# A change to a kernel

A Trainium2 kernel in raw Bass. Each change is traced through the code before it is run; then its result is given, and at the end why.

## The inputs

From the reference program:

~~~python
D_MODEL = 1024
BATCH = 1
SEQ = 256
DEPTH = 2
N_MIXERS = 2
N_LRU_LAYERS = (DEPTH + 1) // 2
N_POOL_LAYERS = DEPTH // 2
D_FF = 11 * D_MODEL // 4
D_RNN = 5 * D_MODEL // 4
LRU_HEADS = 16
LRU_HEAD_DIM = D_RNN // LRU_HEADS
CONV_WIDTH = 4
LRU_C = 8.0
POOL_WINDOWS = (2, 4, 8, 16)
POOL_GROUPS = len(POOL_WINDOWS)
POOL_GROUP_DIM = D_MODEL // POOL_GROUPS
PLE_DIM = 256
RMS_EPS = 1e-6
DA_HEADS = 4
DA_QK_DIM = 64
DA_V_DIM = 2 * DA_QK_DIM
DA_QK_WIDTH = DA_HEADS * 2 * DA_QK_DIM
DA_WIDTH = DA_HEADS * DA_V_DIM
ROPE_THETA = 500000.0
ROT_DIM = DA_QK_DIM // 4
Q_BLOCK = 128
HG_HEADS = 4
HG_K_DIM = 128
HG_V_DIM = 128
HG_K_WIDTH = HG_HEADS * HG_K_DIM
HG_V_WIDTH = HG_HEADS * HG_V_DIM
HG_CHUNK = 64
FFN_HIDDEN = -(-8 * D_MODEL // (3 * 256)) * 256
NORM_EPS = 1e-6
IN_SIZES = (DA_QK_WIDTH, DA_QK_WIDTH, DA_WIDTH,
            HG_K_WIDTH, HG_K_WIDTH, HG_K_WIDTH, HG_V_WIDTH, HG_V_WIDTH,
            D_MODEL, D_MODEL)
IN_WIDTH = sum(IN_SIZES)
def setup_inputs(seed=0):
    out = dict(first_inputs(seed))
    for name, value in second_inputs(seed + 1).items():
        if name != "x":
            out[name + "_2"] = value
    return out
def setup_inputs(seed=0):
    import zlib
    import numpy as np
    out = dict(_drawn_inputs(seed))
    spreads = {}
    factors = {'lru_b_a': 24.319,
     'lru_b_x': 8.0,
     'da_norm_2': 4.692,
     'hg_norm_2': 7.232,
     'ffn_norm_2': 2.906,
     'final_norm_2': 8.271}
    for name, (base, spread) in spreads.items():
        noise = np.random.default_rng([zlib.crc32(name.encode()), seed]).standard_normal(out[name].shape)
        drawn = base * np.exp(spread * noise) if base else spread * noise
        out[name] = __import__('jax').numpy.asarray(drawn.astype(out[name].dtype))
    for name, factor in factors.items():
        out[name] = (out[name] * factor).astype(out[name].dtype)
    return out
~~~

## The kernel

This version passes the check below. Parts that the changes do not touch are left out, as marked.

~~~python
from contextlib import ExitStack
import numpy as np
import concourse.bass as bass
from concourse import mybir
F32 = mybir.dt.float32
F32R = mybir.dt.float32r
I32 = mybir.dt.int32
U8 = mybir.dt.uint8
ALU = mybir.AluOpType
ACT = mybir.ActivationFunctionType
AX_X = mybir.AxisListType.X
P = 128
S = 256
T = S // P
D = 1024
KT = D // P
F = 2816
R = 1280
RT = R // P
HD = 80
# ... lines 21 to 23 left out
FC = 256
CH = F // FC
RAW = 3
RING = 3
AHEAD = 2
HEADS = 4
# ... lines 30 to 49 left out
POOL_M, POOL_B, POOL_S = 4096, 6144, 7168
Z, Q_B, V_B, A_QK, A_V, G_B, GATE_A, GATE_B = 2048, 4096, 5120, 6144, 8192, 9216, 10240, 12288
# ... lines 52 to 58 left out
SCRATCH = 22784
assert BAND + 2 * 2 * GT * 384 <= SCRATCH
def head_pieces():
    out = []
    for head in range(8):
        row = 0
        while row < HD:
            at = head * HD + row
# ... lines 67 to 70 left out
def build(nc, a, out):
    ctx = ExitStack()
    def sb(name, shape, dt=F32):
        return ctx.enter_context(nc.sbuf_tensor(name, shape, dt))
    def sem(name):
        return ctx.enter_context(nc.semaphore(name))
    with ctx:
# ... lines 78 to 81 left out
        xT = sb("xT", [P, RT, 2, S], F32R)
        xTh, xTl = xT[:, :, 0, :], xT[:, :, 1, :]
# ... lines 84 to 87 left out
        ident = sb("ident", [P, P])
        level_mask = sb("level_mask", [P, len(LEVELS), P], U8)
        scr = sb("scr", [P, SCRATCH])
        stat = sb("stat", [P, 132])
        rrow = sb("rrow", [P, S])
        conv_w = sb("conv_w", [P, 4, RT])
        lru_c = sb("lru_c", [P, 4, RT])
# ... lines 95 to 97 left out
        pos_i = sb("pos_i", [P, T], I32)
        rope = sb("rope", [P, 8, T, ROT])
        one_row = sb("one_row", [P, P])
        lbt = sb("lbt", [P, 12, 2, HEADS])
        psA = ctx.enter_context(nc.psum_tensor("psA", [P, 4, 512], F32))
        psD = ctx.enter_context(nc.psum_tensor("psD", [P, 4, 512], F32))
# ... lines 104 to 118 left out
        hi_ready, lo_ready, block_used = sem("hi_ready"), sem("lo_ready"), sem("block_used")
# ... lines 120 to 124 left out
        param_loaded, param_turned = sem("param_loaded"), sem("param_turned")
# ... lines 126 to 132 left out
        first_hi, first_lo = sem("first_hi"), sem("first_lo")
        turned, xTh_ready, xT_ready = sem("turned"), sem("xTh_ready"), sem("xT_ready")
# ... lines 135 to 170 left out
        for i in range(2):
            plan += [("norm", a["ffn1_norm"][i]), ("ffn", a["ffn1_w_gate"][i], a["ffn1_w_up"][i], a["ffn1_w_down"][i], 0.5)]
            plan += [("norm", a["mix_norm"][i]), ("lru",)] if i == 0 else [("pool", a["mix_norm"][i])]
            plan += [("norm", a["ffn2_norm"][i]), ("ffn", a["ffn2_w_gate"][i], a["ffn2_w_up"][i], a["ffn2_w_down"][i], 0.5)]
            plan += [("ple", a["ple_norm"][i], i)]
        for l in range(2):
            plan += [("renorm", a["attn_norm_2"][0], a["final_norm"])] if l == 0 else [("norm", a["attn_norm_2"][1])]
            plan += [("mix", l)]
            plan += [("norm", a["ffn_norm_2"][l]), ("ffn", a["w_gate_2"][l], a["w_up_2"][l], a["w_down_2"][l], 1.0)]
# ... lines 180 to 186 stand in the diff
        RENORM = [s[0] for s in plan if s[0] in ("norm", "renorm", "pool", "ple")].index("renorm")
        gains.append(a["final_norm"])
        row_gains = [s[-1] for s in plan if s[0] in ("renorm", "rescale")]
        BY_ROWS = [(0, 0), (0, 1), (1, 0), (1, 1)]
        BY_COLUMNS = [(0, 0), (1, 0), (0, 1), (1, 1)]
# ... lines 192 to 198 stand in the diff
        PROJ += [(16 + j, 16) for j in range(4)] + [(20 + j, 20) for j in range(4)]
        NP, NL = len(PROJ), len(LEVELS)
        UNITS = 2 * T
# ... lines 202 to 209 left out
        def _(sp):
# ... lines 211 to 217 left out
            def load(n_at, n, src):
                if isinstance(n_at, int):
                    if n_at == 0:
                        return
                    if n_at >= RAW + 2:
                        sp.wait_ge(lo_ready, n_at - RAW + 1)
                else:
                    sp.wait_ge(lo_ready, n_at - (RAW - 1))
                sp.dma_start(dst(n, src), src).then_inc(early_landed[n - RAW] if n in (RAW, RAW + 1) else raw_landed[n % RAW], 16)
            for stage, nxt in zip(plan, plan[1:] + [("end",)]):
                kind = stage[0]
                if kind == "ffn":
# ... lines 230 to 233 left out
                    with sp.Fori(0, (CH - 3) // 2) as j:
                        for e in range(2):
                            up = wg[:, bass.ds((2 * j + (e + 2)) * FC, FC)], wu[:, bass.ds((2 * j + (e + 2)) * FC, FC)]
                            down = wd[bass.ds((2 * j + (e + 1)) * FC, FC), :]
                            for b, src in enumerate([x.rearrange("(k p) f -> p k f", p=P) for x in (*up, down)]):
# ... lines 239 to 253 left out
                if kind == "ple":
# ... lines 255 to 267 left out
            sp.dma_start(out[0, P:2 * P, 512:D], h[:, 1, 512:D]).then_inc(stored, 16)
            sp.wait_ge(stored, 16 * 3)
        @block.gpsimd
# ... lines 271 to 285 stand in the diff
            for m, w in enumerate((a["lru_w_a"][0], a["lru_w_x"][0])):
                for head, row, tile, part, cnt in head_pieces():
                    col = head * HD - (tile - 1) * P
                    for g in range(2):
                        pool.dma_start(band[part:part + cnt, m, g, tile, col:col + HD],
                                       w[8 * g + head, row:row + cnt, :]).then_inc(band_loaded, 16)
            if row_gains:
                pool.dma_start(gain[:], row_gains[0].rearrange("(o d) -> o d", o=1).broadcast_to([P, D])).then_inc(gain_loaded, 16)
            rescaled = updates = 0
            for stage, nxt in zip(plan, plan[1:] + [("end",)]):
                kind = stage[0]
                if kind == "renorm":
                    pool.wait_ge(gain_loaded, 16 * (rescaled + 1))
                    for i, (t, c) in enumerate(BY_COLUMNS):
                        pool.wait_ge(h_ready, 2 * T * updates + i + 1)
# ... lines 301 to 306 left out
                if kind == "pool":
                    pool.wait_ge(pool_loaded, 48)
                    pool.tensor_tensor(view(POOL_B, D), view(POOL_B, D), view(POOL_S, D), ALU.mult).then_inc(rows_biased, 1)
                if kind in ("ffn", "lru", "pool", "ple", "mix", "renorm", "rescale"):
                    updates += 1
                if kind == "lru":
                    pool.wait_ge(h_ready, 2 * T * (updates + 1))
                    pool.dma_start(view(POOL_M, T, 4, S), a["c_pool"]).then_inc(pool_loaded, 16)
                    pool.dma_start(view(POOL_B, D), a["pool_b"].broadcast_to([P, D])).then_inc(pool_loaded, 16)
                    pool.dma_start(view(POOL_S, D), a["pool_scale"].broadcast_to([P, D])).then_inc(pool_loaded, 16)
                if kind == "lru" or kind == "ple" and stage[2] == 0:
                    i = 0 if kind == "lru" else 1
                    pool.wait_ge(h_ready, 2 * T * (updates + 1))
                    pool.dma_start(view(PTOK, T, S), a["p"][i].rearrange("b (t p) d -> p (b t) d", p=P)).then_inc(p_loaded, 16)
                if kind == "lru" or kind == "mix" and stage[1] == 0:
                    l = 0 if kind == "lru" else 1
                    pool.wait_ge(h_ready, 2 * T * (updates + 1))
                    pool.dma_start(view(NRM_DA, 512), a["da_norm_2"][l].rearrange("(o d) -> o d", o=1).broadcast_to([P, 512])).then_inc(mix_loaded, 16)
                    pool.dma_start(view(NRM_HG, 512), a["hg_norm_2"][l].rearrange("(o d) -> o d", o=1).broadcast_to([P, 512])).then_inc(mix_loaded, 16)
                    pool.dma_start(view(LAM, 256), a["da_lambda_2"][l].rearrange("(o i) d -> o (i d)", o=1).broadcast_to([P, 256])).then_inc(mix_loaded, 16)
        def rows_of(ps, t, c, k0=0, k1=4):
            return (ps[:, 0:P * (k1 - k0)].rearrange("p (k s) -> p k s", k=k1 - k0),
                    (slice(4 * c + k0, 4 * c + k1), slice(t * P, (t + 1) * P)))
        norm_pieces = [rows_of(psA[:, 0, :], 0, 0), rows_of(psA[:, 2, :], 1, 0), rows_of(psD[:, 0, :], 0, 1),
                       rows_of(psA[:, 3, :], 1, 1, 0, 2), rows_of(psA[:, 2, :], 1, 1, 2, 4)]
        ple_pieces = [rows_of(psD[:, 2 * t + c, :], t, c) for t, c in BY_COLUMNS]
        merge_pieces = [rows_of(psA[:, 2 * t + c, :], t, c) for t, c in BY_ROWS]
        pool_pieces = [(psA[:, q, :].rearrange("p (k s) -> p k s", k=2), (slice(2 * q, 2 * q + 2), slice(0, S))) for q in range(4)]
        def ple_piece():
            return psA[:, 1, :].rearrange("p (k s) -> p k s", k=2), (slice(8, 10), slice(0, S))
        rec_pieces = [(psD[:, c, :].rearrange("p (k s) -> p k s", k=2), (slice(4 + 2 * c, 6 + 2 * c), slice(0, S))) for c in range(2)]
        att_pieces = [(psA[:, 2 + c, :].rearrange("p (k s) -> p k s", k=2), c) for c in range(2)]
# ... lines 339 to 344 left out
        def span(v):
            return v.rearrange("p a b -> p (a b)")
        @block.scalar
        def _(act):
            st = {"split": 0, "norm": 0, "updates": 0, "piece": 0, "ffn": 0, "step": 0, "rows": 0, "turned": 0, "gate": None, "gain": 0, "rstd": 0, "renorm": 0}
            def step(ins):
                ins.then_inc(act_step, 1)
                st["step"] += 1
            def settle():
                act.wait_ge(act_step, st["step"])
            def split(n_at, n):
# ... lines 356 to 367 left out
                act.activation(hi[:, n % RING, :], raw_of(n), ACT.Copy).then_inc(hi_ready, 1)
            def split_first():
                cs = slice(BW // 2, BW)
                act.wait_ge(raw_landed[0], 16)
                act.activation(hi[:, 0, cs], raw[:, 0, cs], ACT.Copy).then_inc(hi_ready, 1)
# ... lines 373 to 379 left out
            def piece(src, to, turns=True, nth=None):
# ... lines 381 to 392 left out
            def norm_rows(parts, n_next, early=None):
                gate, st["gate"] = st["gate"], None
                if gate:
                    gate(0, 0)
                    gate(1, 0)
                elif not early:
                    split_through(n_next)
                piece(*parts[0], nth=st["gain"])
                if gate:
                    gate(0, 1)
                piece(*parts[1], nth=st["gain"])
                if gate:
                    gate(1, 1)
                piece(*parts[2], nth=st["gain"])
                if early:
                    early()
                for part in parts[3:]:
                    piece(*part, nth=st["gain"])
                st["gain"] += 1
            def norm_stats(late=False):
                k = st["norm"]
                st["norm"] = k + 1
                act.activation(col(SPARE), eps[:, 1:2], ACT.Sqrt)
                for t in range(T):
                    for c in range(2):
                        if late:
                            act.wait_ge(h_ready, 2 * T * (st["updates"] - st["renorm"] + 1))
                        else:
                            act.wait_ge(h_ready, 2 * T * st["updates"] + 2 * t + c + 1)
# ... lines 422 to 428 left out
                if late:
                    st["rstd"] += 1
                if late and st["renorm"]:
# ... lines 432 to 435 left out
                            act.wait_ge(ssq2_ready, 2)
                        act.activation(squares[:, c, :], xn[:, t, half_of[c]], ACT.Square, accum_out=col(SSQ2 + 2 * t + c)).then_inc(ssq2_ready, 1)
                    act.wait_ge(sum2_ready, 1)
# ... lines 439 to 445 stand in the diff
            def constants(part):
                if part == 0:
                    act.wait_ge(cpos_exp, 1)
# ... lines 449 to 453 left out
                if part == 2:
                    act.wait_ge(lb_in, 1)
                    act.activation(lbt[:, 6, :, :], lbt[:, 2, :, :], ACT.Sigmoid, scale=-1.0).then_inc(lb_out, 1)
                if part == 3:
                    act.activation(lbt[:, 4, :, :], lbt[:, 3, :, :], ACT.Exp, scale=-1.0).then_inc(lb_out, 1)
                if part == 4:
                    act.wait_ge(lb_out, 2)
                    act.activation(lbt[:, 5, :, :], lbt[:, 4, :, :], ACT.Ln, bias=eps[:, 1:2]).then_inc(lb_out, 1)
            for stage, nxt in zip(plan, plan[1:] + [("end",)]):
                kind = stage[0]
                if kind in ("norm", "renorm"):
                    norm_rows(norm_pieces, n + 1, split_first if n == 0 else None)
                    if kind == "renorm":
                        st["renorm"] = 1
                        st["updates"] += 1
                if kind == "rescale":
                    norm_stats()
                    act.wait_ge(hg_ready, 2 * T + 1)
# ... lines 472 to 475 left out
                    st["updates"] += 1
                if kind == "pool":
                    norm_stats()
                    split_through(n + 1)
                    for part in pool_pieces:
                        piece(*part, nth=st["gain"])
# ... lines 482 to 484 left out
                    st["updates"] += 1
                if kind == "ffn":
                    def gate_half(used):
                        act.wait_ge(block_used, used)
                        act.activation(gate_l, psA[:, 0:2, S:2 * S], ACT.Copy).then_inc(gate_l_ready, 1)
                    def up_half(used):
                        act.wait_ge(block_used, used)
                        act.activation(up_l, psA[:, 2:4, S:2 * S], ACT.Copy).then_inc(up_l_ready, 1)
# ... lines 493 to 495 left out
                    def prod_high(c_at, c):
                        act.wait_ge(prod_ready, c_at + 1)
                        act.activation(span(prod_hi[:, c % 2]), prod[:, c % 2, :], ACT.Copy).then_inc(prod_hi_ready, 1)
                    c0 = st["ffn"] * CH
# ... lines 500 to 549 left out
                if kind == "lru":
# ... lines 551 to 553 left out
                    def recurrent_gates(g):
                        for ft in range(g * GT, (g + 1) * GT):
                            act.wait_ge(gates_done, ft + 1)
                            act.activation(r[:, ft, :], psD[:, ft % 4, 0:S], ACT.Sigmoid, bias=lru_c[:, 1, ft:ft + 1]).then_inc(gates_ready, 1)
                            act.activation(ig[:, ft, :], psD[:, ft % 4, S:2 * S], ACT.Sigmoid, bias=lru_c[:, 2, ft:ft + 1]).then_inc(gates_ready, 1)
# ... lines 559 to 626 left out
                if kind == "mix":
# ... lines 628 to 678 left out
                    for i, (c, first) in enumerate(PROJ):
# ... lines 680 to 684 left out
                        if i in (10, 11):
                            e = i - 10
                            act.wait_ge(qk_turned, 2 * l + e + 1)
                            act.activation(view(QK_T + 1024 * e, 1024), span(psA[:, 2:4, :]), ACT.Copy).then_inc(qkT_ready, 1)
# ... lines 689 to 720 left out
                        if i >= QUERY:
# ... lines 722 to 725 left out
                            at, wide, fn = {AQ: (A_QK, 512, ACT.Copy), AK: (A_QK + 1024, 512, ACT.Copy), AV: (A_V, 512, ACT.Copy),
# ... lines 727 to 739 left out
                    act.activation(tmp2[:, 0:T * 512], span(psD[:, 0:2, :]), ACT.Square).then_inc(rec_square, 1)
# ... lines 741 to 757 left out
        def _(dve):
            st = {"split": 0, "norm": 0, "updates": 0, "piece": 0, "ffn": 0, "step": 0, "rows": 0, "update": None, "early": 2, "gain": 0, "rescaled": 0, "updated": 0, "renorm": 0, "between": None}
            def step(ins):
                ins.then_inc(dve_step, 1)
                st["step"] += 1
            def settle():
                dve.wait_ge(dve_step, st["step"])
            def split(n_at, n):
                dve.wait_ge(hi_ready, n_at if n_at is not None else n + 1)
                dve.tensor_tensor(lo[:, n % RING, :], raw_of(n), hi[:, n % RING, :].bitcast(F32), ALU.subtract).then_inc(lo_ready, 1)
# ... lines 768 to 773 left out
            def split_first(c):
                cs = slice(c * BW // 2, (c + 1) * BW // 2)
                dve.wait_ge((first_hi, hi_ready)[c], 1)
                dve.tensor_tensor(lo[:, 0, cs], raw[:, 0, cs], hi[:, 0, cs].bitcast(F32), ALU.subtract).then_inc((first_lo, lo_ready)[c], 1)
                st["split"] = c
            def first_high():
                cs = slice(0, BW // 2)
                dve.wait_ge(first_landed, 16)
                dve.tensor_copy(hi[:, 0, cs], raw[:, 0, cs]).then_inc(first_hi, 1)
            def piece(src, to, nth=None):
                st["piece"] += 1
                dve.wait_ge(xTh_ready, st["piece"])
# ... lines 786 to 792 left out
                last.then_inc(xT_ready, 1)
            def inverse_root(count, width, mean, root, v, inv, t_):
                at = lambda c: stat[:, c:c + width]
# ... lines 796 to 828 left out
            def norm_pieces_of(parts, early=None):
                update = st["update"]
                st["norm"] += 1
                st["updated"] = 0
                update(0, 0).then_inc(h_ready, 1)
                update(1, 0).then_inc(h_ready, 1)
                if st["between"] is not None:
                    split_through(st["between"])
                    st["between"] = None
                if early:
                    take_gains(0)
                    first_high()
                piece(*parts[0], nth=st["gain"])
                update(0, 1).then_inc(h_ready, 1)
                piece(*parts[1], nth=st["gain"])
                if early:
                    early(0)
                update(1, 1).then_inc(h_ready, 1)
                piece(*parts[2], nth=st["gain"])
                if early:
                    early(1)
                for part in parts[3:]:
                    piece(*part, nth=st["gain"])
                st["gain"] += 1
# ... lines 853 to 882 left out
            def take_row():
                st["row"] = st.get("row", 0) + 1
                dve.wait_ge(row_done, st["row"])
                dve.tensor_copy(rrow[:], psD[:, 0, 0:S]).then_inc(row_ready, 1)
                dve.wait_ge(row_ready, st["row"])
# ... lines 888 to 903 left out
            def diagonal_of(t):
                dve.wait_ge(ident_loaded, 16)
                return dve.tensor_scalar(turner[:, t, :], ident[:], col(RSTD + t), None, ALU.mult)
# ... lines 907 to 909 left out
            def head_norm(src, nth, root_ready, nrm, factor, to):
# ... lines 911 to 917 left out
                gains_ = scr[:, nrm:nrm + 512].unsqueeze(1).broadcast_to([P, T, 512])
                return dve.scalar_tensor_tensor(rows_, rows_, factor, gains_, ALU.mult, ALU.mult)
            dve.memset(eps[:, 0:1], EPS).then_inc(eps_ready, 1)
            dve.memset(eps[:, 1:2], 1.0).then_inc(eps_ready, 1)
            step(dve.memset(one_row[:], 1.0))
# ... lines 923 to 929 stand in the diff
                    dve.wait_ge(consts_loaded, 16 * CONSTS)
                    step(dve.tensor_copy(level_mask[:], level_words))
                    step(dve.tensor_tensor(lbt[:, 2], lbt[:, 1], lbt[:, 0], ALU.subtract))
                    settle()
                    dve.scalar_tensor_tensor(lbt[:, 3], lbt[:, 2], -1.0, lbt[:, 2], ALU.mult, ALU.max).then_inc(lb_in, 1)
# ... lines 935 to 949 left out
                    step(dve.tensor_scalar(cpos[:, 0, :], lru_c[:, 3, :], -1.0, 0.0, ALU.mult, ALU.max))
# ... lines 951 to 955 left out
                if part == 2:
                    step(dve.tensor_copy(stat[:, 10:12], pos_i[:]))
# ... lines 958 to 983 left out
                if part == 3:
                    dve.wait_ge(lb_out, 3)
                    step(dve.scalar_tensor_tensor(lbt[:, 7], lbt[:, 2], 0.0, lbt[:, 5], ALU.min, ALU.subtract))
                    step(dve.tensor_scalar(lbt[:, 8], lbt[:, 2], -1.0, 0.0, ALU.mult, ALU.min))
                    settle()
                    step(dve.tensor_tensor(lbt[:, 9], lbt[:, 8], lbt[:, 5], ALU.subtract))
                    settle()
                    step(dve.tensor_tensor(lbt[:, 10], lbt[:, 9], lbt[:, 7], ALU.subtract))
# ... lines 992 to 994 left out
                return dve.memset(col(SPARE + 1 + 2 * t + c), 0.0)
            st["update"] = loaded
            n = 0
            for stage, nxt in zip(plan, plan[1:] + [("end",)]):
                kind = stage[0]
                if kind in ("norm", "renorm"):
                    norm_pieces_of(norm_pieces, split_first if n == 0 else None)
                    if kind == "renorm":
                        st["renorm"] = 1
                        st["rescaled"] += 1
                        st["updates"] += 1
                if kind == "rescale":
                    update = st["update"]
                    st["norm"] += 1
# ... lines 1009 to 1019 left out
                    dve.wait_ge(ssq_ready, 2 * T * st["norm"] - 2)
# ... lines 1021 to 1024 left out
                    dve.wait_ge(ssq_ready, 2 * T * st["norm"])
                    rescaled(1, 1).then_inc(row_scaled, 1)
                    st["updates"] += 1
                if kind == "pool":
# ... lines 1029 to 1034 left out
                    def biased(t, c):
                        dve.wait_ge(h_ready, 2 * T * st["updates"] + 2 * t + c + 1)
                        dve.wait_ge(rows_biased, 1)
                        dve.tensor_tensor(xn[:, t, half_of[c]], h[:, t, half_of[c]], view(POOL_B, D)[:, half_of[c]], ALU.add).then_inc(row_biased, 1)
# ... lines 1039 to 1061 left out
                if kind == "ffn":
                    both = lambda v: v.rearrange("p (f s) -> p f s", s=S)
                    def gate_sum(c_at, c):
                        dve.wait_ge(gate_l_ready, c_at + 1)
                        dve.tensor_tensor(both(sil[:, c % 2, :]), psA[:, 0:2, 0:S], gate_l, ALU.add).then_inc(gate_summed, 1)
                    def scaled_gate(c_at, c):
                        dve.wait_ge(gate_summed, c_at + 1)
                        v, row = by_row(sil[:, c % 2, :])
                        dve.tensor_tensor(v, v, row, ALU.mult).then_inc(z_ready, 1)
                    def up_sum(c_at, c):
                        dve.wait_ge(up_l_ready, c_at + 1)
                        dve.tensor_tensor(up[:, c % 2], psA[:, 2:4, 0:S], up_l, ALU.add).then_inc(up_summed, 1)
                    def gated(c_at, c):
                        dve.wait_ge(silu_ready, c_at + 1)
                        dve.wait_ge(up_summed, c_at + 1)
                        dve.tensor_tensor(prod[:, c % 2, :], sil[:, c % 2, :], span(up[:, c % 2]), ALU.mult).then_inc(prod_ready, 1)
                        dve.wait_ge(prod_hi_ready, c_at + 1)
                        dve.tensor_tensor(span(prod_lo[:, c % 2]), prod[:, c % 2, :], span(prod_hi[:, c % 2]).bitcast(F32), ALU.subtract).then_inc(prod_lo_ready, 1)
# ... lines 1080 to 1140 left out
                if kind == "lru":
# ... lines 1142 to 1150 left out
                    def rows_in(i):
                        ps, row = by_row(psA[:, i % 4, :])
                        if i < half:
                            dve.tensor_tensor(xb[:, 2 * i:2 * i + 2, 3:S + 3], ps, row, ALU.mult).then_inc(xb_ready, 1)
                        else:
                            i2 = 2 * (i - half)
                            dve.tensor_tensor(gelu[:, i2:i2 + 2, :], ps, row, ALU.mult).then_inc(gate_in, 1)
# ... lines 1158 to 1244 left out
                if kind == "mix":
# ... lines 1246 to 1252 left out
                    def take_forget(i):
                        dve.wait_ge(block_used, n)
                        ds = slice(512 * i, 512 * (i + 1))
                        ps, row = by_row(psA[:, proj_bank(i), :])
                        dve.tensor_tensor(z2[:, ds].rearrange("p (f s) -> p f s", s=S), ps, row, ALU.mult).then_inc(forget_evac, 1)
# ... lines 1258 to 1261 left out
                    def take_query(i):
                        dve.wait_ge(block_used, n)
                        ps, row = by_row(psA[:, proj_bank(i), :])
                        dve.tensor_tensor(view(Q_B + 512 * (i - FORGET), 2, S), ps, row, ALU.mult).then_inc(query_evac, 1)
# ... lines 1266 to 1454 left out
                    for part in rec_pieces:
                        piece(*part)
# ... lines 1457 to 1461 left out
                    for t in range(T):
                        step(dve.scalar_tensor_tensor(mrg[:, t, :], ga[:, t, :], 1.0, span(psA[:, 2 * t:2 * t + 2, :]), ALU.add, ALU.mult))
                    split_through(n)
                    for t in range(T):
                        for c in range(2):
# ... lines 1467 to 1470 left out
                            if (t, c) == (1, 0):
                                piece(*merge_pieces[0])
                    piece(*merge_pieces[1])
                    piece(*merge_pieces[2])
                    split_through(n + 1)
                    piece(*merge_pieces[3])
# ... lines 1477 to 1480 left out
                    def mixed(t, c, n=n, columns=by_columns(nxt)):
                        summed(t, c, n, columns)
                        return dve.scalar_tensor_tensor(h[:, t, half_of[c]], psD[:, 2 * t + c, :], 0.5, h[:, t, half_of[c]], ALU.mult, ALU.add)
                    st["update"], st["early"] = mixed, 3
# ... lines 1485 to 1491 stand in the diff
                def high(f, k0, k1, begin=True):
                    for k in range(k0, k1):
                        for x in (xTh, xTl):
                            pe.matmul(to[:, f * S:(f + 1) * S], w_hi[:, k, f * P:(f + 1) * P], x[:, k, :],
                                      start=(begin and f == 0 and k == 0 and x is xTh), stop=False)
                def low(f, k0, k1, begin=False):
                    for k in range(k0, k1):
                        last = pe.matmul(to[:, f * S:(f + 1) * S], w_lo[:, k, f * P:(f + 1) * P], xTh[:, k, :],
                                         start=(begin and f == 0 and k == 0), stop=(f == 1 and k == KT - 1))
                    return last
                if fresh:
# ... lines 1503 to 1519 stand in the diff
                    high(1, 0, KT)
                    pe.wait_ge(lo_ready, n_at)
                    low(0, 0, KT)
                    last = low(1, 0, KT)
                last.then_inc(block_used, 1)
            def feature_pairs(n_at, n, bank, fresh=False):
                w_hi = hi[:, n % RING, :].rearrange("p (k f) -> p k f", f=FC)
                w_lo = lo[:, n % RING, :].rearrange("p (k f) -> p k f", f=FC)
                def high(f, k0, k1, begin=True):
                    for k in range(k0, k1):
                        if k == 0 and not begin:
                            for e in range(2):
                                pe.matmul(psA[:, bank + f, e * S:(e + 1) * S], w_hi[:, k, f * P:(f + 1) * P], xT[:, k, e, :], start=False, stop=False)
                            continue
                        pe.matmul(psA[:, bank + f, :], w_hi[:, k, f * P:(f + 1) * P], xT[:, k].rearrange("p e s -> p (e s)"),
                                  start=(k == 0), stop=False)
                def low(f, k0, k1, begin=False):
                    for k in range(k0, k1):
                        last = pe.matmul(psA[:, bank + f, 0:S], w_lo[:, k, f * P:(f + 1) * P], xTh[:, k, :],
                                         start=(begin and k == 0), stop=(k == KT - 1))
                    return last
                if fresh and n:
# ... lines 1542 to 1567 stand in the diff
                    pe.wait_ge(hi_ready, n_at)
                    high(0, 0, KT)
                    high(1, 0, KT)
                    pe.wait_ge(lo_ready, n_at)
                    low(0, 0, KT)
                    last = low(1, 0, KT)
                last.then_inc(block_used, 1)
            def tokens(n_at, n, to):
                w_hi = hi[:, n % RING, :].rearrange("p (k f) -> p k f", f=FC)
                w_lo = lo[:, n % RING, :].rearrange("p (k f) -> p k f", f=FC)
                pe.wait_ge(hi_ready, n_at)
                for t in range(T):
                    for k in range(KT):
                        for x in (xTh, xTl):
                            pe.matmul(to[:, t * FC:(t + 1) * FC], x[:, k, t * P:(t + 1) * P], w_hi[:, k, :],
                                      start=(t == 0 and k == 0 and x is xTh), stop=False)
                pe.wait_ge(lo_ready, n_at)
                for t in range(T):
                    for k in range(KT):
                        last = pe.matmul(to[:, t * FC:(t + 1) * FC], xTh[:, k, t * P:(t + 1) * P], w_lo[:, k, :],
                                         start=False, stop=(t == 1 and k == KT - 1))
                last.then_inc(block_used, 1)
            def share(n, x_hi, x_lo, to, t, cs, first, final, terms=(0, 1, 2)):
                w_hi = hi[:, n % RING, :].rearrange("p (k f) -> p k f", f=D)
                w_lo = lo[:, n % RING, :].rearrange("p (k f) -> p k f", f=D)
                ts = slice(t * P, (t + 1) * P)
                for k in range(2):
                    for e in terms:
                        x, w = ((x_hi, w_hi), (x_lo, w_hi), (x_hi, w_lo))[e]
# ... lines 1597 to 1600 left out
            def contract(n_at, n, x_hi, x_lo, to, first=False, final=False):
                pe.wait_ge(hi_ready, n_at)
                for t in range(T):
                    share(n, x_hi, x_lo, to, t, (0, 1), first, False, (0, 1))
                pe.wait_ge(lo_ready, n_at)
# ... lines 1606 to 1608 left out
            def contract_last(n, x, y, to, first=False, y_ready_at=None, nxt=None, late=False):
                if nxt and by_columns(nxt):
                    st["turns"] = turns_of(nxt, 2 * T * (st["updates"] + 1))
                    if late:
                        pe.wait_ge(hi_ready, n + 1)
                        for t, c in ((0, 0), (1, 0), (0, 1)):
                            share(n, *x, to, t, (c,), first, False, (0, 1))
                        pe.wait_ge(lo_ready, n + 1)
# ... lines 1617 to 1620 left out
                    pe.wait_ge(lo_ready, n + 2)
                    if y_ready_at is not None:
# ... lines 1623 to 1625 left out
                    if late:
                        share(n, *x, to, 1, (1,), first, False).then_inc(block_used, 1)
                    st["turns"](0)
# ... lines 1629 to 1635 stand in the diff
                share(n, *x, to, 1, (0,), first, False)
                pe.wait_ge(lo_ready, n + 2)
                if y_ready_at is not None:
# ... lines 1639 to 1643 left out
            def xT_rows(k):
                return xTh[:, k:k + 2], xTl[:, k:k + 2]
            def xT_pieces(k):
                st["piece"] += k
                pe.wait_ge(xT_ready, st["piece"])
            def xTh_pieces(k):
                pe.wait_ge(xTh_ready, st["piece"] + k)
            def turn(to, rows_, k, t):
                return pe.transpose(to, rows_[:, t, k * P:(k + 1) * P], ident[:])
            def turns_of(nxt, ready):
                parts = ple_pieces if nxt[0] == "ple" else norm_pieces
                def turns(i):
                    if ready is None:
                        pe.wait_ge(x_loaded[i], 16)
                    else:
                        pe.wait_ge(h_ready, ready + i + 1)
                    for ps, (ks, ts) in parts[i:] if i == 3 else parts[i:i + 1]:
# ... lines 1661 to 1663 left out
                return turns
            def row_of_scales():
                st["norm"] += 1
                pe.wait_ge(turner_ready, T * st["norm"])
# ... lines 1668 to 1670 left out
            def turn_gains(i):
# ... lines 1672 to 1676 left out
                pe.transpose(psD[:, 3, 0:rows_in.shape[0]], rows_in, ident[0:rows_in.shape[0], 0:rows_in.shape[0]]).then_inc(gains_turned, 1)
# ... lines 1678 to 1684 left out
            for stage, nxt in zip(plan, plan[1:] + [("end",)]):
                kind = stage[0]
                if kind == "norm" and n == 0:
                    turn_gains(0)
                    st["turns"] = turns_of(stage, None)
                    st["turns"](0)
                    st["turns"](1)
                    warm(6)
                    st["turns"](2)
                if kind == "pool":
                    windows = view(POOL_M, T, 4, S)
                    st["norm"] += 1
                    for t in range(T):
                        pe.wait_ge(h_ready, 2 * T * st["updates"] + 2 * (t + 1))
                        pe.wait_ge(turner_ready, T * (st["norm"] - 1) + t + 1)
                        for k in range(KT):
                            to = psA[:, k // 2, (k % 2) * S + t * P:(k % 2 + 1) * S]
# ... lines 1702 to 1705 left out
                    pe.wait_ge(lo_ready, n + 1)
                    w_hi, w_lo = (v[:, n % RING, :].rearrange("p (k f) -> p k f", f=FC) for v in (hi, lo))
                    st["turns"] = turns_of(nxt, 2 * T * (st["updates"] + 1))
# ... lines 1709 to 1723 stand in the diff
                    def down(n_at, n, c_at, c, first=False):
                        pe.wait_ge(prod_lo_ready, c_at)
                        contract(n_at, n, prod_hi[:, c % 2], prod_lo[:, c % 2], psD, first)
                    def gates(n_at, n, c_at, fresh=False):
                        pe.wait_ge(gate_summed, c_at)
                        feature_pairs(n_at, n, 0, fresh)
                    def ups(n_at, n, c_at):
                        pe.wait_ge(up_summed, c_at)
# ... lines 1732 to 1739 stand in the diff
                    if st["ffn"] == 0:
                        turn_gains(1)
                    ups(n + 4, n + 3, c0 + 1)
                    if st["ffn"] == 0:
# ... lines 1744 to 1755 left out
                    if nxt[0] == "ple":
                        pe.wait_ge(gate_summed, c0 + CH)
                        pe.wait_ge(p_loaded, 16 * (nxt[2] + 1))
                        for t in range(T):
                            for k in range(2):
                                last = turn(psA[:, 1, k * S + t * P:k * S + (t + 1) * P], view(PTOK, T, S), k, t)
                        last.then_inc(turned, 1)
                    x, y = ((prod_hi[:, c % 2], prod_lo[:, c % 2]) for c in (CH - 2, CH - 1))
                    contract_last(n + 2, x, y, psD, y_ready_at=c0 + CH, nxt=nxt)
                    n += 4
                    st["ffn"] += 1
                if kind == "lru":
                    half = R // FC
                    band, xc = view(BAND, 2, 2, GT, 384), view(L_XC, RT, S)
# ... lines 1770 to 1803 left out
                if kind == "ple":
                    xT_pieces(1)
                    pe.wait_ge(lo_ready, n + 1)
                    share(n, *xT_rows(KT), psA, 0, (0, 1), True, True)
                    st["turns"](3)
                    share(n, *xT_rows(KT), psA, 1, (0, 1), True, True).then_inc(block_used, 1)
# ... lines 1810 to 1818 left out
                if kind == "mix":
# ... lines 1820 to 1824 left out
                    def pair(i):
                        k0 = (NL + 1) * l
                        pe.wait_ge(scaled_ready, k0 + i + 2)
                        if i < 0:
                            pe.wait_ge(query_evac, 2 * l + 2)
                        if i >= 0:
                            pe.wait_ge(pair_taken, k0 + i + 1)
# ... lines 1832 to 1922 left out
                    pe.wait_ge(lo_ready, n + 1)
# ... lines 1924 to 1930 left out
                    share(n, prod_hi[:, 1], prod_lo[:, 1], psA, 1, (0, 1), False, True).then_inc(block_used, 1)
# ... lines 1932 to 1944 left out
                    pe.wait_ge(lo_ready, n + 1)
# ... lines 1946 to 1991 left out
~~~

## The check

Each version is built for the chip and then run in the instruction-level simulator with its race detector on. The run must end, and the outputs must be finite and agree with the reference within bounds. A version can fail by a data race, a semaphore race, a deadlock, NaN or inf, wrong values, a read of memory that it has not written, or a refusal by the build. The simulator fills memory that was never written with NaN and refuses most reads of bytes that still belong to an earlier tile.

## Change 1, to the kernel above

~~~diff
--- before.py
+++ after.py
@@ -180,7 +180,7 @@
         plan += [("rescale", a["final_norm_2"])]
         BLOCKS = {"norm": 0, "renorm": 0, "rescale": 0, "ffn": 3 * CH, "lru": 2 * R // FC + R // (2 * P), "pool": 1, "ple": KT // 2 + 1,
                   "mix": 6 * D // FC + 8}
-        CONSTS = 11
+        CONSTS = 3
         TOTAL = sum(BLOCKS[s[0]] for s in plan)
         POOL_AT = sum(BLOCKS[s[0]] for s in plan[:[s[0] for s in plan].index("pool")])
         gains = [s[1] for s in plan if s[0] in ("norm", "renorm", "pool", "ple")]
@@ -192,7 +192,8 @@
         def by_columns(nxt):
             return nxt[0] in ("norm", "renorm", "ple")
         gain_rows = scr[0:KT, POOL_B:POOL_B + P], scr[0:(len(gains) - 1) * KT, POOL_S:POOL_S + P]
-        param_rows = scr[0:RT, POOL_B + P:POOL_B + 2 * P]
+        NPAR = 8 * RT + 4 * HEADS
+        param_rows = scr[0:NPAR, POOL_B + P:POOL_B + 2 * P]
         gain_cols = slice(0, 1), slice(1, len(gains))
         FF, FB, QB, IB, AQ, AK, AV, GB_ = 8, 10, 6, 12, 0, 2, 4, 14
         PROJ = [(c + j, c) for c in (FF, FB, QB, AQ, AK, AV, IB, GB_) for j in range(2)]
@@ -271,15 +272,17 @@
         def _(pool):
             band = view(BAND, 2, 2, GT, 384)
             pool.memset(scr[:, BAND:BAND + 2 * 2 * GT * 384], 0.0).then_inc(band_zeroed, 1)
+            pool.dma_start(param_rows[0:4 * RT, :], a["lru_conv_w"][0].rearrange("k (f p) -> (k f) p", p=P)).then_inc(param_loaded, 16)
+            for i, v in enumerate((a["lru_conv_b"], a["lru_b_a"], a["lru_b_x"], a["lru_a_param"])):
+                pool.dma_start(param_rows[(4 + i) * RT:(5 + i) * RT, :], v[0].rearrange("(f p) -> f p", p=P)).then_inc(param_loaded, 16)
+            for l in range(2):
+                for e in range(2):
+                    at = 8 * RT + (2 * l + e) * HEADS
+                    pool.dma_start(param_rows[at:at + HEADS, :], a["hg_lb_logits_2"][e, l, :].rearrange("(f p) -> f p", p=P)).then_inc(param_loaded, 16)
             for i, g in enumerate(gains[1:]):
                 pool.dma_start(gain_rows[1][i * KT:(i + 1) * KT, :], g.rearrange("(k p) -> k p", p=P)).then_inc(gains_loaded, 16)
             for t_, src in ((level_words, a["c_level"]), (rope_in[:], a["c_freq"]),
-                            (pos_i[:], a["positions_2"].rearrange("b (t p) -> p (b t)", p=P)),
-                            (conv_w[:], a["lru_conv_w"][0].rearrange("k (f p) -> p k f", p=P)),
-                            (lru_c[:, 0, :], a["lru_conv_b"][0].rearrange("(f p) -> p f", p=P)),
-                            (lru_c[:, 1, :], a["lru_b_a"][0].rearrange("(f p) -> p f", p=P)),
-                            (lru_c[:, 2, :], a["lru_b_x"][0].rearrange("(f p) -> p f", p=P)),
-                            *((lbt[:, l, e, :], a["hg_lb_logits_2"][e, l, :].rearrange("(f p) -> p f", p=P)) for l in range(2) for e in range(2))):
+                            (pos_i[:], a["positions_2"].rearrange("b (t p) -> p (b t)", p=P))):
                 pool.dma_start(t_, src, allow_slow_non_contiguous=True).then_inc(consts_loaded, 16)
             pool.wait_ge(band_zeroed, 1)
             pool.wait_ge(hi_ready, RAW + 2)
@@ -439,7 +442,6 @@
                     act.activation(stat[:, ROOT2:ROOT2 + 2], stat[:, SUM2:SUM2 + 2], ACT.Sqrt, bias=eps[:, 0:1], scale=1.0 / D).then_inc(rms2_ready, 1)
             act.dma_start(gain_rows[0], gains[0].rearrange("(k p) -> k p", p=P)).then_inc(first_gain_loaded, 16)
             act.dma_start(ident[:], a["c_ident"]).then_inc(ident_loaded, 16)
-            act.dma_start(param_rows, a["lru_a_param"][0].rearrange("(k p) -> k p", p=P)).then_inc(param_loaded, 16)
             act.wait_ge(eps_ready, 2)
             act.activation(col(SPARE), eps[:, 1:2], ACT.Copy)
             n = 0
@@ -923,7 +925,9 @@
             def constants(part):
                 if part == 0:
                     dve.wait_ge(param_turned, 1)
-                    step(dve.tensor_copy(lru_c[:, 3, :], psD[:, 2, 0:RT]))
+                    step(dve.tensor_copy(span(lru_c), psD[:, 2, 4 * RT:8 * RT]))
+                    step(dve.tensor_copy(span(conv_w), psD[:, 2, 0:4 * RT]))
+                    step(dve.tensor_copy(lbt[:, 0:2].rearrange("p a b c -> p (a b c)"), psD[:, 2, 8 * RT:NPAR]))
                     settle()
                     dve.scalar_tensor_tensor(cpos[:, 0, :], lru_c[:, 3, :], -1.0, lru_c[:, 3, :], ALU.mult, ALU.max).then_inc(cpos_exp, 1)
                 if part == 1:
@@ -1485,7 +1489,7 @@
                     st["updates"] += 1
         @block.tensor
         def _(pe):
-            st = {"norm": 0, "piece": 0, "ffn": 0, "updates": 0, "row": 0, "turns": None}
+            st = {"norm": 0, "piece": 0, "ffn": 0, "updates": 0, "row": 0, "turns": None, "turn_late": False}
             def features(n_at, n, to, fresh=False):
                 w_hi = hi[:, n % RING, :].rearrange("p (k f) -> p k f", f=FC)
                 w_lo = lo[:, n % RING, :].rearrange("p (k f) -> p k f", f=FC)
@@ -1503,17 +1507,25 @@
                     pe.wait_ge(lo_ready, n_at)
                     xTh_pieces(2)
                     low(0, 0, 4, True)
+                    if st["turn_late"]:
+                        st["turns"](2)
+                        st["turn_late"] = False
                     low(1, 0, 4, True)
                     xT_pieces(2)
                     high(0, 0, 4, False)
                     st["turns"](3)
                     high(1, 0, 4, False)
-                    for k0, k1 in ((4, 6), (6, 8)):
-                        xT_pieces(1 if k0 == 6 else 2)
-                        high(0, k0, k1)
-                        high(1, k0, k1)
-                        low(0, k0, k1)
-                        last = low(1, k0, k1)
+                    xTh_pieces(2)
+                    low(0, 4, 6)
+                    low(1, 4, 6)
+                    xT_pieces(2)
+                    high(0, 4, 6)
+                    high(1, 4, 6)
+                    xT_pieces(1)
+                    high(0, 6, 8)
+                    high(1, 6, 8)
+                    low(0, 6, 8)
+                    last = low(1, 6, 8)
                 else:
                     pe.wait_ge(hi_ready, n_at)
                     high(0, 0, KT)
@@ -1542,26 +1554,46 @@
                     pe.wait_ge(lo_ready, n_at)
                     xTh_pieces(2)
                     low(0, 0, 4, True)
+                    if st["turn_late"]:
+                        st["turns"](2)
+                        st["turn_late"] = False
                     low(1, 0, 4, True)
                     xT_pieces(2)
                     high(0, 0, 4, False)
                     st["turns"](3)
                     high(1, 0, 4, False)
+                    xTh_pieces(2)
+                    low(0, 4, 6)
+                    low(1, 4, 6)
+                    xT_pieces(2)
+                    high(0, 4, 6)
+                    high(1, 4, 6)
+                    xT_pieces(1)
+                    high(0, 6, 8)
+                    high(1, 6, 8)
+                    low(0, 6, 8)
+                    last = low(1, 6, 8)
+                elif fresh:
+                    pe.wait_ge(first_hi, 1)
+                    xTh_pieces(2)
+                    for e in range(2):
+                        if e:
+                            xT_pieces(2)
+                        for f in range(2):
+                            if e and f:
+                                st["turns"](3)
+                            for k in range(4):
+                                pe.matmul(psA[:, bank + f, e * S:(e + 1) * S], w_hi[:, k, f * P:(f + 1) * P], xT[:, k, e, :],
+                                          start=(e == 0 and k == 0), stop=False)
+                    pe.wait_ge(first_lo, 1)
+                    low(0, 0, 4)
+                    low(1, 0, 4)
                     for k0, k1 in ((4, 6), (6, 8)):
                         xT_pieces(1 if k0 == 6 else 2)
+                        pe.wait_ge(hi_ready, 1)
                         high(0, k0, k1)
                         high(1, k0, k1)
-                        low(0, k0, k1)
-                        last = low(1, k0, k1)
-                elif fresh:
-                    for k0, k1 in ((0, 4), (4, 6), (6, 8)):
-                        xT_pieces(1 if k0 == 6 else 2)
-                        pe.wait_ge(hi_ready if k0 else first_hi, 1)
-                        high(0, k0, k1)
-                        if k0 == 0:
-                            st["turns"](3)
-                        high(1, k0, k1)
-                        pe.wait_ge(lo_ready if k0 else first_lo, 1)
+                        pe.wait_ge(lo_ready, 1)
                         low(0, k0, k1)
                         last = low(1, k0, k1)
                 else:
@@ -1629,7 +1661,10 @@
                     share(n + 1, *y, to, 0, (1,), False, True).then_inc(rows_done, 1)
                     st["turns"](1)
                     share(n + 1, *y, to, 1, (1,), False, True).then_inc(block_used, 1)
-                    st["turns"](2)
+                    if late:
+                        st["turn_late"] = True
+                    else:
+                        st["turns"](2)
                     return
                 pe.wait_ge(lo_ready, n + 1)
                 share(n, *x, to, 0, (0, 1), first, False)
@@ -1709,15 +1744,19 @@
                     for t, c in BY_COLUMNS:
                         for g in (2 * c, 2 * c + 1):
                             if t == 0:
-                                xT_pieces(1)
+                                xTh_pieces(1)
                             to = psD[:, 2 * t + g // 2, (g % 2) * FC:(g % 2 + 1) * FC]
-                            for k in range(2):
-                                for e, (x, w) in enumerate(((xTh, w_hi), (xTh, w_lo), (xTl, w_hi))):
-                                    last = pe.matmul(to, x[:, 2 * g + k, t * P:(t + 1) * P], w[:, 2 * g + k, :],
-                                                     start=(k == 0 and e == 0), stop=(k == 1 and e == 2))
+                            for x in (xTh, xTl):
+                                if t == 0 and x is xTl:
+                                    xT_pieces(1)
+                                for k in range(2):
+                                    for w in (w_hi, w_lo) if x is xTh else (w_hi,):
+                                        last = pe.matmul(to, x[:, 2 * g + k, t * P:(t + 1) * P], w[:, 2 * g + k, :],
+                                                         start=(k == 0 and x is xTh and w is w_hi), stop=(k == 1 and x is xTl))
                         last.then_inc(block_used if (t, c) == (1, 1) else rows_done, 1)
-                        if (t, c) != (0, 0):
+                        if (t, c) in ((1, 0), (0, 1)):
                             st["turns"](t + 2 * c - 1)
+                    st["turn_late"] = True
                     n += 1
                 if kind == "ffn":
                     c0 = st["ffn"] * CH
@@ -1732,8 +1771,8 @@
                         feature_pairs(n_at, n, 2)
                     feature_pairs(n + 1, n, 0, fresh=True)
                     if st["ffn"] == 0:
-                        pe.wait_ge(param_loaded, 16)
-                        pe.transpose(psD[:, 2, 0:RT], param_rows, ident[0:RT, 0:RT]).then_inc(param_turned, 1)
+                        pe.wait_ge(param_loaded, 16 * 9)
+                        pe.transpose(psD[:, 2, 0:NPAR], param_rows, ident[0:NPAR, 0:NPAR]).then_inc(param_turned, 1)
                     feature_pairs(n + 2, n + 1, 2)
                     gates(n + 3, n + 2, c0 + 1)
                     row_of_scales()
~~~

### Trace

1. The diff, in order.
 - `CONSTS` goes from 11 to 3.
 - `NPAR = 8 * RT + 4 * HEADS`; `param_rows` grows from 10 rows to NPAR rows at scr columns POOL_B+128..POOL_B+256.
 - gpsimd issues the parameter DMAs (`param_loaded`) and drops eight strided loads; scalar drops its own parameter DMA.
 - `constants(0)` copies psD bank 2 into `lru_c`, `conv_w` and `lbt[:, 0:2]`.
 - `st["turn_late"]` is added; `features` and `feature_pairs` may run `turns(2)` after `low(0, 0, 4, True)`, and split the k 4..8 work.
 - The `fresh` branch for n == 0 starts its matmuls on `xTh_pieces(2)`.
 - `contract_last(late)` and the pool stage postpone `turns(2)`; pool products start on xTh.
 - The transpose into psD bank 2 grows to NPAR columns and waits for `16 * 9`.

2. Counts. The remaining const list is level, freq, positions: three DMAs, 48, matching `16 * CONSTS`. Parameters: 1 + 4 + 4 = 9 DMAs, 144, matching `16 * 9`. The PE waits for the full total, so no partial completion can meet it.

3. Layout. NPAR = 80 + 16 = 96, within 128 partitions and one bank (384 bytes of 2 KiB). Conv row k*10+f lands in flattened `conv_w` column k*10+f. Vectors i = 0..3 occupy rows 40..79, and `psD[:, 2, 40:80]` fills `lru_c` as conv_b, b_a, b_x, a_param, the former indices with slot 3 as a_param. Logits row 80+(2l+e)*4+h matches the flattening of `lbt[:, 0:2]`, which is 8l+4e+h. The identity slice is 96 by 96. The values are right.

4. Who writes `conv_w`, `lru_c`, `lbt` before the first read? Three DVE `step` copies, then `settle()` waits for them. ACT's `lru_c` reads come in the lru stage, after `act.wait_ge(cpos_exp, 1)`, which DVE increments after that settle; ACT's lbt work waits for `lb_in`. DVE's subtraction on lbt is in part 1, after the settle. Closed.

5. Could the larger `param_rows` meet the band memset? The memset covers all partitions of its columns, and the earlier rows 0..9 were loaded by scalar at these same columns with no wait on `band_zeroed`; adding rows in the same columns introduces no new column. The offset BAND is left out, so nothing finer can be checked.

6. `features` and `feature_pairs`, k 4..8. `norm_pieces`: piece 0 is t0, k 0..4 in psA bank 0; piece 1 is t1, k 0..4 in psA bank 2; piece 2 is t0, k 4..8 in psD bank 0; piece 3 is t1, k 4..6 in psA bank 3; piece 4 is t1, k 6..8 in psA bank 2. After `xT_pieces(2)`, `xTh_pieces(2)` covers pieces 2 and 3, so `low(.., 4, 6)` reads finished xTh. Then 2 + 1 more pieces make 5. The last `low(1, 6, 8)` carries the stop. Closed.

7. Does postponing `turns(2)` deadlock? DVE's pieces 0 and 1, its four updates and the `between` split precede `piece(*parts[2])`; ACT's `split_through(n_next)` precedes its piece 0. The PE's `xTh_pieces(2)` needs only turns 0 and 1. The printed order gives no cycle. Pool is followed by norm and ffn, whose first call is `feature_pairs(..., fresh=True)` and consumes the flag.

8. Pool products: `xTh_pieces(1)` waits for piece+1, then `xT_pieces(1)` advances the count. Destinations are psD banks while `pool_pieces` lie in psA, so no evacuation is overwritten. Start falls on the first xTh, w_hi product and stop on k == 1 with xTl: closed.

9. Now n == 0. The PE executes `pe.wait_ge(first_hi, 1)` and `xTh_pieces(2)`, i.e. `xTh_ready` >= 2. First trip e = 0, f = 0, k = 0 with bank = 0 writes `psA[:, 0, 0:256]`, start=True. Piece 0 sits in `psA[:, 0, :]`. Is every reader of that bank finished? ACT's is: it raises `xTh_ready`. DVE's `piece(src, to, nth)` receives the same PSUM source, waits for `xTh_ready` and then produces the low half, signalling `xT_ready`. The removed code waited `xT_pieces(2)` before any matmul here; now that wait stands only under `if e:`.

10. Could another wait cover it? `first_hi` comes from `first_high()`, issued by DVE before `piece(*parts[0])`. `first_lo` is waited for only after both e passes. ACT's piece 1 runs on the scalar engine from psA bank 2 and need not follow DVE's piece 0 by any printed line. The n == 0 turns wait for `x_loaded`, not `h_ready`. So DVE's read of bank 0 and the PE's write to it are unordered. The body of DVE's `piece` is left out, but its source argument and its wait for xTh indicate source minus high half.

11. The same question for `turn_late`. Formerly `turns(2)` waited for h_ready `ready + 3`, from `update(0, 1)`, which DVE issues after `piece(*parts[0])`; the Trainium skill gives VectorE a strict FIFO queue. That wait therefore stood between DVE's read of psA bank 0 and the PE's first `low(0, 0, 4, True)`. Now, after pool, that low writes `psA[:, 0, 0:S]` first and `turns(2)` comes behind it. Before it stand `lo_ready` and `xTh_pieces(2)`, neither of which follows DVE's piece 0: `between` is split before it. The hazard repeats here and, where ple calls with `late`, there.

12. What does an overlap mean? The Trainium skill's PSUM page says a TensorE write and a VectorE access to the same bank and quadrant at once are a collision that the hardware does not arbitrate. Here the bytes themselves coincide too, columns 0..255.

13. Weighing. Parameter counts, layouts, piece counts and stage order close. The unordered pair on psA bank 0 is met already in the first ffn and again after pool. It needs no rare schedule for a detector that looks for an ordering path. The remaining doubt is the unprinted body of `piece`, which could read another copy or be ordered by an unprinted ACT wait. The forecast is a data race.

Verdict before the run: it fails with a data race (chance of passing: 23 in 100).

### Result

The version failed with a data race.

~~~text
PsumBankConflict: PSUM bank conflict (core 0): PE WRITE(psA) and the earlier DVE READ(psA) both use PSUM bank 0, partitions 0-31, and nothing orders them: the earlier instruction is DVE instruction #11 and engine PE is only synchronized with DVE instructions through #7.
Prior Instruction I-2874 : DVE TensorScalarPtr out=[dt.float32r@xT_set+1792:[[5120, 128], [1, 128]]] in=[dt.float32@psA_set+384:[[2048, 128], [1, 128]], dt.float32@gain_col_set+3:[[104, 128], [1, 1]], dt.float32@xT_set+1536:[[5120, 128], [1, 128]]] op0=AluOpType.mult reverse0=False op1=AluOpType.subtract reverse1=False apply_transpose=False is_tensor_scalar_addr=False is_scalar_tensor_tensor=True is_tensor_tensor_scan=False negate_second_output=False  update:S[xT_ready]++1
Current Instruction I-5480 :  PE Matmult wait:S[xTh_ready]>=2 out=[dt.float32@psA_set:[[2048, 128], [1, 256]]] in=[dt.float32r@xT_set:[[5120, 128], [1, 256]], dt.float32r@hi_set:[[6144, 128], [1, 128]]] start_tensor_calc=True stop_tensor_calc=False tile_size=(128, 128) tile_position=(0, 0) 
~~~

## Trying a fix

Step 9 found this fault: I-5480 is the first `n == 0` product, holding only `xTh_ready` >= 2, and I-2874, DVE #11, ends piece 0 with `xT_ready`. Step 11 names its twins. All three entries need `xT_ready` for piece 0 only, keeping `turns(2)` late.

~~~diff
--- before.py
+++ after.py
@@ -1506,4 +1506,5 @@
                 if fresh:
                     pe.wait_ge(lo_ready, n_at)
+                    pe.wait_ge(xT_ready, st["piece"] + 1)
                     xTh_pieces(2)
                     low(0, 0, 4, True)
@@ -1553,4 +1554,5 @@
                 if fresh and n:
                     pe.wait_ge(lo_ready, n_at)
+                    pe.wait_ge(xT_ready, st["piece"] + 1)
                     xTh_pieces(2)
                     low(0, 0, 4, True)
@@ -1576,4 +1578,5 @@
                 elif fresh:
                     pe.wait_ge(first_hi, 1)
+                    pe.wait_ge(xT_ready, st["piece"] + 1)
                     xTh_pieces(2)
                     for e in range(2):
~~~

The increment that ends DVE's piece 0, on I-2874 when `n == 0`, now precedes the first write to `psA` bank 0 in each fresh block. Piece 0 needs only turn 0, already issued, so the wait closes no cycle, and `st["piece"]` is not advanced, so later counts hold. Bank 2 stays guarded by `xT_pieces(2)` before `turns(3)`. The remaining risk is a second fault hidden by this early stop, in the pool products, the late turns or the larger parameter transpose. Chance of passing: 83 in 100.

The patched version passed the check.

The run confirms that an order after DVE's piece 0 cures the reported conflict; it was not run on a chip. The first early products give up their overlap with that piece. The two `lo_ready` entries were not tested alone, and their wait is redundant where `turns(2)` ran earlier. "Needs only turn 0" is too narrow: DVE also issues `update(0, 0)` and `update(1, 0)` before piece 0, then the split of `between` where one is set, and, when `n == 0`, `take_gains(0)` and `first_high()` as well. That these close no cycle rests partly on left-out lines and on the run, which ended.

## Why change 1 failed

The deciding rule, from the Trainium skill's PSUM page, guards PSUM by bank and quadrant, not by address. Before the change, `xT_pieces(2)` at the head of the `n == 0` branch, and `turns(2)` ahead of the later fresh blocks, protected bank 0. On a chip, accesses that overlap in time are a collision with wrong reads, and the start matmul can overwrite k = 0 and 1 of piece 0 before DVE reads them.

The trace in hindsight. Steps 9 and 10 decided it and hold. Recounted: NPAR is 80 + 16 = 96; 9 DMAs give 144; 11 - 8 = 3 constants. The message bears out the guess in step 10 about the left-out body of DVE's `piece`: it reads `psA` and subtracts the high half. Step 12's shared columns hold for k = 0 and 1, not for the named pair, whose read is k = 3. Step 11's hazard was not reached by the failing run; the patched version orders those entries as well. That nothing else ordered them rests on left-out lines: where ACT's `gate` is set, what it waits for, the body of ACT's `piece`, and the calls of `contract_last` with `late`. No run shown settles it. Step 5 can be closed without the left-out offset BAND: the kernel before the change passed with rows 0..9 loaded into these same columns without a wait on `band_zeroed`.

To carry over. When a consumer is started on an earlier "half ready" signal, check which engines may still read or write the PSUM bank it will write, and whether the dropped later wait, or a wait moved with another block, was what ordered those accesses.
